# A change to a kernel

A Trainium2 kernel in Tile for eight cores. Each change is traced through the code before it is run; then its result is given, and at the end why.

## The reference

~~~python
import math
import jax, jax.numpy as jnp
from jax import lax
import numpy as np
D_MODEL = 1024
BATCH = 1
SEQ = 1024
DEPTH = 1
ATT_HEADS = 8
HEAD_DIM = 64
ATT_WIDTH = ATT_HEADS * HEAD_DIM
CONV_GROUPS = 8
CONV_WIDTH = D_MODEL - ATT_WIDTH
CONV_K = 3
FFN_CONV_K = 3
D_FF = 2816
Q_BLOCK = 128
RMS_EPS = 1e-6
IN_COLS = 3 * ATT_WIDTH + 3 * CONV_WIDTH + 2 * D_MODEL
IN_SPLITS = (ATT_WIDTH, 2 * ATT_WIDTH, 3 * ATT_WIDTH,
             3 * ATT_WIDTH + CONV_WIDTH, 3 * ATT_WIDTH + 2 * CONV_WIDTH,
             3 * ATT_WIDTH + 3 * CONV_WIDTH, 3 * ATT_WIDTH + 3 * CONV_WIDTH + D_MODEL)
kernel_name = "hybrid_stickbreak_shortconv_convffn"
def rms_norm(x, g):
    xf = x.astype(jnp.float32)
    var = jnp.mean(xf * xf, axis=-1, keepdims=True)
    return (xf * lax.rsqrt(var + RMS_EPS) * g.astype(jnp.float32)).astype(x.dtype)
def causal_dwconv(u, w):
    kw = w.shape[0]
    s = u.shape[1]
    up = jnp.pad(u, ((0, 0), (kw - 1, 0), (0, 0)))
    y = up[:, 0:s, :] * w[0]
    for i in range(1, kw):
        y = y + up[:, i:i + s, :] * w[i]
    return y
def stick_breaking_attention(q, k, v):
    _, _, s, dh = q.shape
    scale = 1.0 / math.sqrt(dh)
    outs = []
    for blk in range(s // Q_BLOCK):
        t0 = blk * Q_BLOCK
        t1 = t0 + Q_BLOCK
        qb = q[:, :, t0:t1]
        kb = k[:, :, :t1]
        vb = v[:, :, :t1]
        z = jnp.einsum("bhqd,bhkd->bhqk", qb, kb).astype(jnp.float32) * scale
        t_idx = t0 + jnp.arange(Q_BLOCK)[:, None]
        s_idx = jnp.arange(t1)[None, :]
        strict = s_idx < t_idx
        log_keep = jnp.where(strict, jax.nn.log_sigmoid(-z), 0.0)
        later = lax.cumsum(log_keep, axis=3, reverse=True) - log_keep
        w = jnp.where(strict, jnp.exp(jax.nn.log_sigmoid(z) + later), 0.0)
        outs.append(jnp.einsum("bhqk,bhkd->bhqd", w, vb.astype(jnp.float32)))
    return jnp.concatenate(outs, axis=2).astype(q.dtype)
def setup_float32(seed: int = 0) -> dict:
    key = jax.random.key(0)
    ks = jax.random.split(key, 14)
    f32 = jnp.float32
    def nrm(k, shape, fan_in):
        return jax.random.normal(k, shape, f32) * (fan_in ** -0.5)
    def gain(k):
        return 1.0 + 0.05 * jax.random.normal(k, (DEPTH, D_MODEL), f32)
    return {
        "x": jax.random.normal(ks[0], (BATCH, SEQ, D_MODEL), f32),
        "norm_mix_pre": gain(ks[1]),
        "w_in": nrm(ks[2], (DEPTH, D_MODEL, IN_COLS), D_MODEL),
        "conv_mix_w": nrm(ks[3], (DEPTH, CONV_K, CONV_WIDTH), CONV_K),
        "w_att_branch": nrm(ks[4], (DEPTH, ATT_WIDTH, D_MODEL), ATT_WIDTH),
        "w_conv_branch": nrm(ks[5], (DEPTH, CONV_WIDTH, D_MODEL), CONV_WIDTH),
        "w_out": nrm(ks[6], (DEPTH, D_MODEL, D_MODEL), D_MODEL),
        "norm_mix_post": gain(ks[7]),
        "norm_ffn_pre": gain(ks[8]),
        "w_up": nrm(ks[9], (DEPTH, D_MODEL, 2 * D_FF), D_MODEL),
        "conv_ffn_w": nrm(ks[10], (DEPTH, FFN_CONV_K, 2 * D_FF), FFN_CONV_K),
        "w_down": nrm(ks[11], (DEPTH, D_FF, D_MODEL), D_FF),
        "norm_ffn_post": gain(ks[12]),
    }
def reference_float32(x, norm_mix_pre, w_in, conv_mix_w, w_att_branch, w_conv_branch, w_out,
              norm_mix_post, norm_ffn_pre, w_up, conv_ffn_w, w_down, norm_ffn_post):
    b, s, _ = x.shape
    for l in range(DEPTH):
        h = rms_norm(x, norm_mix_pre[l])
        proj = h @ w_in[l]
        q, k, v, cb, cc, cx, g_att, g_conv = jnp.split(proj, IN_SPLITS, axis=-1)
        def heads(t):
            return t.reshape(b, s, ATT_HEADS, HEAD_DIM).transpose(0, 2, 1, 3)
        o = stick_breaking_attention(heads(q), heads(k), heads(v))
        y_att = o.transpose(0, 2, 1, 3).reshape(b, s, ATT_WIDTH) @ w_att_branch[l]
        y_conv = (cb * causal_dwconv(cc * cx, conv_mix_w[l])) @ w_conv_branch[l]
        merged = jax.nn.sigmoid(g_att) * y_att + jax.nn.sigmoid(g_conv) * y_conv
        x = x + rms_norm(merged @ w_out[l], norm_mix_post[l])
        h = rms_norm(x, norm_ffn_pre[l])
        u = causal_dwconv(h @ w_up[l], conv_ffn_w[l])
        a, g = jnp.split(u, 2, axis=-1)
        f = (jax.nn.gelu(g, approximate=True) * a) @ w_down[l]
        x = x + rms_norm(f, norm_ffn_post[l])
    return x
_drawn_inputs = setup_float32
def setup_float32(seed=0):
    import zlib
    import numpy as np
    out = dict(_drawn_inputs(seed))
    spreads = {}
    factors = {}
    for name, (base, spread) in spreads.items():
        noise = np.random.default_rng([zlib.crc32(name.encode()), seed]).standard_normal(out[name].shape)
        drawn = base * np.exp(spread * noise) if base else spread * noise
        out[name] = __import__('jax').numpy.asarray(drawn.astype(out[name].dtype))
    for name, factor in factors.items():
        out[name] = (out[name] * factor).astype(out[name].dtype)
    return out
def setup_inputs():
    return {k: jnp.asarray(v).astype(jnp.bfloat16) for k, v in setup_float32(0).items()}
def reference(**inputs):
    out = reference_float32(**{k: v.astype(jnp.float32) for k, v in inputs.items()})
    return jax.tree.map(lambda v: v.astype(jnp.bfloat16), out)
~~~

## The kernel

This version passes the check below. Lines that stand in the diff are not repeated here, as marked.

~~~python
# ... lines 1 to 3 stand in the diff
from concourse import masks
from concourse.libnrt import PhysicalAddress, get_dma_mask_from_physical, logical_to_physical_core_id
from concourse.replica_groups import get_hbm_peer
dt = mybir.dt
BF = dt.bfloat16
F32 = dt.float32
AF = mybir.ActivationFunctionType
ALU = mybir.AluOpType
ENG = mybir.EngineType
GROUPS = [list(range(8))]
# ... lines 14 to 26 stand in the diff
    x, w_in, w_up, w_down = ins["x"], ins["w_in"], ins["w_up"], ins["w_down"]
    out = outs[0]
    V, S, T, G = nc.vector, nc.scalar, nc.tensor, nc.gpsimd
    pid = nc.sync.partition_id()
    maskdram = nc.inline_tensor(
        np.array([[0.0] * 2 + [1.0] * 2] + [[1.0] * 4] * 7, dtype=np.float32), name="halo_mask")
    def after(later, earlier):
        tc.add_manual_dep(
            later.ins, earlier.ins.name,
            mybir.DependencyInfo(mybir.DependencyClass.Sync, mybir.DependencyReason.DATA),
            reason="pace the weight stream")
    def behind(later, earlier):
        tc.add_manual_dep(
            later.ins, earlier.ins.name,
            mybir.DependencyInfo(mybir.DependencyClass.NoSync, mybir.DependencyReason.DATA),
            reason="issue order")
        return later
    loads = []
    def wload(o, i, lag=4):
        d = nc.sync.dma_start(out=o, in_=i)
        if len(loads) >= lag:
            after(d, loads[-lag])
        loads.append(d)
        return d
    with tc.sbuf_pool(name="keep", bufs=1) as keep, tc.sbuf_pool(name="big", bufs=1) as big, \
            tc.psum_pool(name="ps", bufs=1) as ps:
        def bank(tag, bufs, dtype=F32, cols=512):
            return ps.tile([128, cols], dtype, tag=tag, bufs=bufs, name=tag)
        mm = lambda dtype=F32, cols=512: bank("mm", 1, dtype, cols)
        cur = [0]
        def at(off, shape, dtype, name):
            n = int(np.prod(shape[1:])) * (4 if dtype == F32 else 2)
            cur[0] = off + (n + 31) // 32 * 32
            return big.tile(shape, dtype, name=name, offset=off)
        nxt = lambda shape, dtype, name: at(cur[0], shape, dtype, name)
        R0, R1, R2 = 0, 16384, 32768
        hall = [[at(R0 + 8192 * h + 4096 * q, [128, 8, 4, 64], BF, f"hall{h}{q}") for q in range(2)] for h in range(2)]
        cur[0] = R1
        wT = [nxt([128, 8, 128], BF, f"wT{i}") for i in range(3)]
        xo = nxt([128, 1024], BF, "xo")
        R1b = cur[0]
        wT += [nxt([128, 8, 128], BF, f"wT{i}") for i in range(3, 5)]
        xn = nxt([128, 1024], BF, "xn")
        hmine = [[nxt([128, 4, 64], BF, f"hmine{h}{q}") for q in range(2)] for h in range(2)]
        cur[0] = R2
        wac = nxt([128, 8, 1024], BF, "wac")
        wo = nxt([128, 8, 1024], BF, "wo")
        wu = [nxt([128, 2, 8, 256 if j < 5 else 128], BF, f"wu{j}") for j in range(6)]
        wd = [nxt([128, 1024], BF, f"wd{j}") for j in range(11)]
        R4 = cur[0]
        qz = nxt([128, 1024], BF, "qz")
        kz = nxt([128, 1024], BF, "kz")
        vcb = nxt([128, 1024], BF, "vcb")
        vtok = nxt([128, 8, 128], BF, "vtok")
        cv = nxt([128, 1024], BF, "cv")
        ut = nxt([128, 1026], BF, "ut")
        es = [nxt([128, 512], F32, f"e{i}") for i in range(3)]
        sps = [nxt([128, 512], BF, f"sp{i}") for i in range(3)]
        ws = [nxt([128, 512], BF, f"w{i}") for i in range(3)]
        tss = [nxt([128, 512], BF, f"ts{i}") for i in range(2)]
        R5 = cur[0]
        xh = at(R1b + 4096, [4, 1024], BF, "xh")
        ident = keep.tile([128, 128], BF, name="ident")
        onesm = keep.tile([128, 128], BF, name="onesm")
        onesm4 = keep.tile([128, 128], BF, name="onesm4")
        g_postB = keep.tile([128, 8, NB], BF, name="g_postB")
        g_ffnB = keep.tile([128, 8, NB], BF, name="g_ffnB")
        pairm = keep.tile([128, 128], F32, name="pairm")
        vecs = keep.tile([128, 160], F32, name="vecs")
        epsc = keep.tile([128, 1], F32, name="epsc")
        xT = keep.tile([128, 2, 8, NB], BF, name="xT")
        x1T = keep.tile([128, 2, 8, NB], BF, name="x1T")
        h2 = [keep.tile([128, 2, 8, NB], BF, name=f"h2_{h}") for h in range(2)]
        frecv = [keep.tile([128, 512], BF, name=f"frecv{h}") for h in range(2)]
        x1tok = [keep.tile([128, 512], BF, name=f"x1tok{h}") for h in range(2)]
        g_fpost = keep.tile([128, 512], BF, name="g_fpost")
        oc = keep.tile([128, 1026], BF, name="oc")
        gs = keep.tile([128, 2, 1026], BF, name="gs")
        ocin = [keep.tile([128, 8, NB], BF, name=f"ocin{h}") for h in range(2)]
        gsin = [keep.tile([128, 2, 8, NB], BF, name=f"gsin{h}") for h in range(2)]
        ntri = keep.tile([128, 128], BF, name="ntri")
        nones = keep.tile([128, 128], BF, name="nones")
        m01 = keep.tile([128, 128], BF, name="m01")
        mneg = keep.tile([128, 128], BF, name="mneg")
        s1 = keep.tile([90, 128], BF, name="s1")
        s3 = keep.tile([3, 128], BF, name="s3")
        cmix = keep.tile([128, 3], F32, name="cmix")
        hm4 = keep.tile([4, 1], F32, name="hm4")
        ssq = keep.tile([128, 2], F32, name="ssq")
        rstd = keep.tile([128, 1], F32, name="rstd")
        s0 = keep.tile([8, 128], BF, name="s0")
        g_pre = keep.tile([128, 8], F32, name="g_pre")
        g_post = vecs[:, 8:16]
        g_ffn = vecs[:, 16:24]
        def cw(i, c):
            o = 24 + 33 * (c // 11) + 11 * i + c % 11
            return vecs[:, o:o + 1]
        apid = S.partition_id()
        nc.sync.dma_start(out=xo[0:64, :], in_=x[0, bass.ds(pid * 64, 64), :])
        S.dma_start(out=xo[64:128, :], in_=x[0, bass.ds(apid * 64 + 512, 64), :])
        S.preload_act_table_set("natural_log_exp_and_others")
        V.memset(s3[:], 0.0)
        V.memset(s1[:], 0.0)
        g8 = lambda nm: ins[nm][0].rearrange("(a b) -> a b", b=128)
        nc.sync.dma_start(out=s0[:], in_=g8("norm_mix_pre"))
        def win(t, half, c0, n):
            src = w_in[0].rearrange("(k p) c -> p k c", p=128)
            return wload(wT[t][:, :, half: half + n], src[:, :, bass.ds(c0, n)], lag=6)
        win(3, 0, pid * 128 + 3072, 128)
        win(4, 0, pid * 128 + 4096, 128)
        pb = pid % 2
        with tc.collective(replica_groups=GROUPS, shared_outs=[t[:] for hh in hall for t in hh], sems=4, stream="h") as cc:
            masks.make_identity(nc, ident[:])
            V.memset(epsc[:], EPS)
            V.memset(onesm[:], 1.0 / 1024)
            V.memset(onesm4[:], 1.0 / 4096)
            masks.make_lower_triangular(nc, ntri[:], val=-1.0, diag=True)
            G.memset(nones[:], -1.0)
            G.memset(m01[:], 1.0)
            G.affine_select(out=m01[:], in_=m01[:], pattern=[[1, 128]], compare_op=ALU.is_gt,
                            fill=0.0, base=0, channel_multiplier=-1)
            G.memset(mneg[:], 0.0)
            G.affine_select(out=mneg[:], in_=mneg[:], pattern=[[1, 128]], compare_op=ALU.is_gt,
                            fill=-1e30, base=0, channel_multiplier=-1)
            V.memset(oc[:, 0:2], 0.0)
            V.memset(ut[:, 0:2], 0.0)
            V.memset(qz[64:128, :], 0.0)
            V.memset(kz[64:128, :], 0.0)
            V.memset(vtok[:, :, 64:128], 0.0)
            V.memset(gs[:, :, 0:2], 0.0)
            pv0 = bank("av", 1, BF, 1024)
            T.transpose(pv0[:, 0:8], s0[:], ident[0:8, 0:8])
            V.tensor_copy(g_pre[:], pv0[:, 0:8])
            for h in range(2):
                R = slice(64 * h, 64 * h + 64)
                S.activation(xn[R, 0:512], xo[R, 0:512], AF.Square, accum_out=ssq[R, 0:1])
                V.scalar_tensor_tensor(xn[R, 512:1024], xo[R, 512:1024], 1.0, xo[R, 512:1024], op0=ALU.mult, op1=ALU.mult,
                                       accum_out=ssq[R, 1:2])
                V.tensor_tensor(rstd[R], ssq[R, 0:1], ssq[R, 1:2], op=ALU.add)
                S.activation(rstd[R], rstd[R], AF.Ln, bias=epsc[R], scale=1.0 / 1024)
                norm_exp = S.activation(rstd[R], rstd[R], AF.Exp, scale=-0.5)
                V.tensor_scalar(xn[R], xo[R], rstd[R], None, op0=ALU.mult)
                pt = mm(BF, 512)
                for k in range(8):
                    T.transpose(pt[:, k * 64:(k + 1) * 64], xn[R, k * 128:(k + 1) * 128], ident[R, R])
                for q in range(2):
                    hm = V.tensor_tensor(hmine[h][q][:], pt[:, 256 * q:256 * q + 256].rearrange("p (k t) -> p k t", t=64),
                                         g_pre[:, 4 * q:4 * q + 4].unsqueeze(2).to_broadcast([128, 4, 64]), op=ALU.mult)
                    inc = cc.remote_dma_broadcast_einops(
                        hall[h][q][:].rearrange("p r k t -> p r (k t)"), hmine[h][q][:].rearrange("p k t -> p (k t)"),
                        remote_sem=cc.sems[2 * h + q], repeat="R p f -> S p R f")
            for h in range(2):
                for q in range(2):
                    cc.wait_inc(cc.sems[2 * h + q], inc, acquire=[hall[h][q][:]])
        scratch = bank("av", 1)
        for _ in range(10):
            T.matmul(scratch[:, 0:256], hmine[0][0][:, 0:2, :].rearrange("p a b -> p (a b)"),
                     hmine[0][0][:].rearrange("p a b -> p (a b)"), start=True, stop=True)
        def small_vectors():
            pv = mm(BF, 1024)
            T.transpose(pv[:, 0:90], s1[:], ident[0:90, 0:90])
            T.transpose(pv[:, 156:159], s3[:], ident[0:3, 0:3])
            d = V.tensor_copy(vecs[:, 0:90], pv[:, 0:90])
            tc.add_manual_dep(d.ins, hm.ins.name, mybir.DependencyInfo(
                mybir.DependencyClass.NoSync, mybir.DependencyReason.DATA), reason="behind the first norm")
# ... lines 192 to 197 stand in the diff
        win(0, 0, pid * 64, 64)
        win(0, 64, pid * 64 + 512, 64)
        win(2, 0, pid * 64 + 2048, 64)
        win(2, 64, pid * 64 + 2560, 64)
        gpid = G.partition_id()
        G.dma_start(out=xh[0:2, :], in_=x[0, bass.ds((gpid * 64 + 1022) % 1024, 2), :])
        G.dma_start(out=xh[2:4, :], in_=x[0, bass.ds(gpid * 64 + 510, 2), :])
        G.dma_start(out=hm4[:], in_=maskdram[bass.ds(gpid, 1), :].rearrange("a b -> b a"))
        G.dma_start(out=s1[8:16, :], in_=g8("norm_mix_post"))
        G.dma_start(out=s1[16:24, :], in_=g8("norm_ffn_pre"))
        G.dma_start(out=s3[:, 64:128], in_=ins["conv_mix_w"][0, :, :])
        cfw = ins["conv_ffn_w"][0].rearrange("i (c b) -> i c b", b=128)
        gpb = gpid % 2
        for part in range(2):
            for i in range(3):
                c0 = 24 + 33 * part + 11 * i
                G.dma_start(out=s1[c0:c0 + 11, :], in_=cfw[i, bass.ds(gpb * 11 + 22 * part, 11), :])
        for r in range(0, 8, 2):
            wload(wac[0:64, r:r + 2, :], ins["w_att_branch"][0].rearrange("(r c) n -> c r n", c=64)[:, r:r + 2, :])
            wload(wac[64:128, r:r + 2, :], ins["w_conv_branch"][0].rearrange("(r c) n -> c r n", c=64)[:, r:r + 2, :])
        for b in range(2):
            wload(g_fpost[64 * b:64 * b + 64, :],
                  ins["norm_ffn_post"][0:1, 512 * b:512 * b + 512].to_broadcast([64, 512]))
        for k in range(8):
            wload(wo[:, k, :], ins["w_out"][0].rearrange("(k p) n -> p k n", p=128)[:, k, :])
        upv = w_up[0].rearrange("(k p) c -> p k c", p=128)
        for j in range(6):
            n = 256 if j < 5 else 128
            for part in range(2):
                for kk in range(0, 8, 4):
# ... lines 228 to 254 stand in the diff
            with tc.collective(replica_groups=GROUPS, shared_outs=[gsin[h][:]], sems=1, stream=f"g{h}") as cc:
                inc = 0
                for gi in range(2):
                    inc += cc.remote_dma_broadcast_einops(
                        gsin[h][:, gi], overlap(gs[:, gi], 512 * h, 8, 64, NB),
                        remote_sem=cc.sems[0], rearrange="R p S f -> S p R f")
                cc.wait_inc(cc.sems[0], inc, acquire=[gsin[h][:]])
        def exchange_heads(h):
            with tc.collective(replica_groups=GROUPS, shared_outs=[ocin[h][:]], sems=1, stream=f"o{h}") as cc:
                inc = cc.remote_dma_broadcast_einops(
                    ocin[h][:], overlap(oc[:], 512 * h, 8, 64, NB),
# ... lines 266 to 279 stand in the diff
            V.tensor_copy(vtok[:, 4 * h:4 * h + 4, 0:64], pvt[:, 0:256].rearrange("p (j d) -> p j d", d=64))
        last_exp, att_set = [None], []
        rs_set, rs_ops, gelus = [], [], []
        def table_set(name, *earlier):
            d = S.preload_act_table_set(name)
# ... lines 285 to 304 stand in the diff
                sp = rot(sps, "sp")
# ... lines 306 to 342 stand in the diff
            V.tensor_scalar(c, ut[H, t0:t0 + 512], cmix[H, 0:1], None, op0=ALU.mult)
            V.scalar_tensor_tensor(c, ut[H, t0 + 1:t0 + 513], cmix[H, 1:2], c, op0=ALU.mult, op1=ALU.add)
            V.scalar_tensor_tensor(c, ut[H, t0 + 2:t0 + 514], cmix[H, 2:3], c, op0=ALU.mult, op1=ALU.add)
            V.tensor_tensor(oc[H, 2 + t0:514 + t0], c, vcb[H, t0:t0 + 512], op=ALU.mult)
        def residual():
            behind(V.tensor_scalar(xh[:], xh[:], hm4[:], None, op0=ALU.mult), last_exp[0])
            pr = mm(BF, 1024)
# ... lines 350 to 355 stand in the diff
            V.tensor_copy(xT[:, :, :, 0:2], pr2[:, 0:32].rearrange("p (k h t) -> p h k t", h=2, t=2))
        def newton_rsqrt(ms, n):
            v, y, t = [keep.tile([128, NB], F32, name=f"rs{i}", tag=f"rs{i}", bufs=1)[:, 0:n] for i in range(3)]
            V.tensor_scalar(v, ms, EPS, None, op0=ALU.add)
            V.tensor_scalar(y.bitcast(dt.int32), v.bitcast(dt.int32), -0.5, 1597463007.0, op0=ALU.mult, op1=ALU.add)
            for _ in range(3):
                V.scalar_tensor_tensor(t, v, -0.5, y, op0=ALU.mult, op1=ALU.mult)
                V.tensor_tensor(t, t, y, op=ALU.mult)
                V.scalar_tensor_tensor(y, t, 1.5, y, op0=ALU.add, op1=ALU.mult)
            return y
        def rsqrt(ms, n, scale=1.0):
            r = keep.tile([128, NB], F32, name="r", tag="r", bufs=4)[:, 0:n]
# ... lines 368 to 374 stand in the diff
                for c in range(4):
                    ct = 4 * b + c
                    for r in range(8):
                        T.matmul(ya[:, c * NB:(c + 1) * NB], wac[0:64, r, ct * 128:(ct + 1) * 128], ocin[h][0:64, r, :],
# ... lines 379 to 390 stand in the diff
                for b in range(2):
                    for c in range(4):
                        ct = 4 * b + c
# ... lines 394 to 410 stand in the diff
                V.tensor_tensor(a[:], m2g[:, cs, :], r1.unsqueeze(1).to_broadcast([128, 4, NB]), op=ALU.mult)
# ... lines 412 to 461 stand in the diff
        fj = nxt([128, 512], BF, "fj")
        cur[0] = R4
        yos = [nxt([128, 512], BF, f"yo{h}") for h in range(2)]
        yts = [nxt([128, 512], F32, f"yt{h}") for h in range(2)]
        fsend = [nxt([128, 512], BF, f"fsend{h}") for h in range(2)]
        cur[0] = R5
# ... lines 468 to 473 stand in the diff
            p = bank(tag, bufs)
            ts = []
            for part in (1, 0):
                u = p[:, part * 2 * NB: (part + 1) * 2 * NB].rearrange("p (s t) -> p s t", t=NB)
                for k in range(8):
                    T.matmul(u, wu[j // 2][:, part, k, (j % 2) * 128:(j % 2) * 128 + 128],
                             h2[h][:, :, k, :], start=(k == 0), stop=(k == 7))
            for part in (1, 0):
                ct = 11 * part + j
                u = p[:, part * 2 * NB: (part + 1) * 2 * NB].rearrange("p (s t) -> p s t", t=NB)
                t0 = t0s[c2["t"] % NT0][:]
                c2["t"] += 1
                S.activation(t0, u[:, :, 0:64], AF.Copy, scale=cw(0, ct))
# ... lines 487 to 496 stand in the diff
                b = k // 4
                T.transpose(px[64 * b:64 * b + 64, 128 * (k % 4):128 * (k % 4) + 128], x1T[:, h, k, 2:NB], ident[:])
# ... lines 499 to 513 stand in the diff
            V.tensor_tensor(yts[h][:], f[:], g_fpost[:], op=ALU.mult)
            S.activation(fj[:, 256:512], f[:, 256:512], AF.Square, accum_out=fs[:, 1:2])
            pm = mm()
            for i in range(2):
                T.matmul(pm[:, 0:1], pairm[:], fs[:, i:i + 1], start=(i == 0), stop=(i == 1))
            fr = rsqrt(pm[:, 0:1], 1) if h == 1 else newton_rsqrt(pm[:, 0:1], 1)
            V.scalar_tensor_tensor(yos[h][:], yts[h][:], fr, x1tok[h][:], op0=ALU.mult, op1=ALU.add)
        def send(h):
            with tc.collective(replica_groups=GROUPS, shared_outs=[yall[h][0][:], yall[h][1][:]], sems=2,
                               stream=f"y{h}") as cc:
                for arm in tc.SwitchCoreId([ENG.Pool], n=128):
                    r = arm.logical % 8
                    dst = logical_to_physical_core_id(arm.logical - r, arm.node_id_4)
                    pa = PhysicalAddress.from_phys(dst, node_id=arm.node_id_4)
                    cc.remote_dma(yall[h][r // 4][:, r % 4, :], yos[h][:], remote_sem=cc.sems[r // 4], pid=pa.pnc,
                                  routing_id=pa.rid, dma_engine_mask=get_dma_mask_from_physical(int(arm), dst))
                    if r == 0:
                        for g in range(2):
# ... lines 532 to 553 stand in the diff
~~~

## The check

Each version is built for the chip and then run in the instruction-level simulator with its race detector on. The run must end, and the outputs must be finite and agree with the reference within bounds. A version can fail by a data race, a semaphore race, a deadlock, NaN or inf, wrong values, a read of memory that it has not written, or a refusal by the build. The simulator fills memory that was never written with NaN and refuses most reads of bytes that still belong to an earlier tile. Tile gives a tile its slot at its first write; tiles of one tag take their slots in the order in which the code first writes them, while other ready work may be reordered; a deadlock over slots is found when the kernel is built. The race detector takes semaphore waits and drains, with what follows from them, as order. Queue order serves between TensorE's matmuls and transposes, except in the row-tile case below; on another engine it does not order a compute instruction's write after an earlier compute instruction's read, whatever the distance. It also counts as data races, when nothing orders them, two engines on one PSUM bank and 32-partition quadrant, reads included; two matmuls from different row tiles of one tiling mode into one bank and quadrant; and two Pool instructions in which different Q7 cores both read or both write the same 16 partitions, the cores being counted from each operand's start partition. A wait on an engine's compute instruction covers its earlier compute instructions. Most reads of SBUF or PSUM bytes last written under another tensor's name are refused, padding included.

## Change 1, to the kernel above

~~~diff
--- before.py
+++ after.py
@@ -1,3 +1,4 @@
+import itertools
 import numpy as np
 import concourse.bass as bass
 from concourse import mybir
@@ -14,13 +15,14 @@
 EPS = 1e-6
 NB = 66
 NT0 = 18
+NGL = 4
 def input_shard_spec():
     return {"conv_mix_w": (None, None, ("core_a", "core_b", "hbm")), "w_down": (None, "hbm", None)}
 def overlap(ap2d, col0, n, stride, width):
     part = list(ap2d.ap)[0]
     return bass.AP(ap2d.tensor, ap2d.offset + col0, [list(part), [stride, n], [1, width]])
 def kernel(tc, ins, outs):
-    with tc.manual_schedule(engines={ENG.Pool, ENG.SP}):
+    with tc.manual_schedule(engines={ENG.Pool, ENG.SP, ENG.PE}):
         body(tc, ins, outs)
 def body(tc, ins, outs):
     nc = tc.nc
@@ -192,6 +194,7 @@
             V.tensor_copy(cmix[:], pv[:, 156:159])
             V.tensor_scalar(g_postB[:], g_post.unsqueeze(2).to_broadcast([128, 8, NB]), 0.5, None, op0=ALU.mult)
             V.tensor_copy(g_ffnB[:], g_ffn.unsqueeze(2).to_broadcast([128, 8, NB]))
+            yield
         d = win(1, 0, pid * 64 + 1024, 64)
         after(d, hm)
         win(1, 64, pid * 64 + 1536, 64)
@@ -228,27 +231,39 @@
                     wload(wu[j][:, part, kk:kk + 4], upv[:, kk:kk + 4, bass.ds(pb * 1408 + 2816 * part + 256 * j, n)])
         for j in range(11):
             wload(wd[j][:], w_down[0, 128 * j:128 * (j + 1), :])
-        early = ["m", "m", "mm"]
-        def proj(t, h):
-            if early:
-                tag = early[0]
-                early.append(early.pop(0))
-                p = bank(tag, 2 if tag == "m" else 1)
-            else:
-                p = mm()
-            for k in range(8):
+        NBUF = {"mm": 1, "z": 2, "P": 2, "av": 1, "m": 2}
+        def proj_part(p, t, h, ks):
+            for k in ks:
                 T.matmul(p[:].rearrange("p (r t) -> p r t", t=64), wT[t][:, k, :], hall[h][k // 4][:, :, k % 4, :],
                          start=(k == 0), stop=(k == 7))
+        def proj(t, h, tag):
+            p = bank(tag, NBUF[tag])
+            for k in range(0, 8, 2):
+                proj_part(p, t, h, (k, k + 1))
+                yield
             return p
+        def run(*gens):
+            for g in gens:
+                for _ in g:
+                    pass
+        def weave(main, *fill):
+            it = itertools.chain(*fill)
+            for n in main:
+                for _ in range(n):
+                    next(it, None)
+            run(it)
         cnt = {"e": 0, "sp": 0, "w": 0, "ts": 0}
         def rot(lst, key):
             cnt[key] += 1
             return lst[(cnt[key] - 1) % len(lst)]
         gate_ops, gate_set = [], []
-        def gates(h):
+        def gates(h, tag):
+            ps = [bank(tag, 2) for _ in range(2)]
+            for q in range(2):
+                for gi in range(2):
+                    proj_part(ps[gi], 3 + gi, h, range(4 * q, 4 * q + 4))
             for gi in range(2):
-                p = proj(3 + gi, h)
-                g = S.activation(gs[:, gi, 2 + 512 * h: 514 + 512 * h], p[:], AF.Tanh, scale=0.5)
+                g = S.activation(gs[:, gi, 2 + 512 * h: 514 + 512 * h], ps[gi][:], AF.Tanh, scale=0.5)
                 behind(g, gate_set[0])
                 gate_ops.append(g)
         def exchange_gates(h):
@@ -266,14 +281,15 @@
                     remote_sem=cc.sems[0], rearrange="R p S f -> S p R f")
                 cc.wait_inc(cc.sems[0], inc, acquire=[ocin[h][:]])
         L, H = slice(0, 64), slice(64, 128)
-        def qkv(h):
+        def qkv(h, tags):
             t0 = 512 * h
             c = slice(t0, t0 + 512)
-            p = proj(0, h)
+            p = yield from proj(0, h, tags[0])
             S.mul(qz[L, c], p[L, :], 0.125)
             V.tensor_copy(kz[L, c], p[H, :])
-            p = proj(1, h)
+            p = yield from proj(1, h, tags[1])
             V.tensor_copy(vcb[:, c], p[:])
+            yield
             pvt = mm(BF, 512)
             for j in range(4):
                 T.transpose(pvt[:, j * 64:(j + 1) * 64], vcb[L, t0 + 128 * j: t0 + 128 * (j + 1)], ident[0:64, 0:64])
@@ -285,20 +301,20 @@
             for e in earlier:
                 behind(d, e)
             return d
-        def attention(h):
+        def attention(h, u):
             t0 = 512 * h
             top = 4 * h + 3
             av = bank("av", 1)
-            prev = None
-            for i in range(top, -1, -1):
+            N = top + 1
+            sps_, ws_, zs_, prevs = {}, {}, {}, {0: None}
+            def geom(n):
+                i = top - n
                 c0 = max(0, 128 * (i - 4 * h))
-                diag = i >= 4 * h
-                n = 512 - c0
-                cs = slice(c0, 512)
-                ki = kz[:, 128 * i:128 * (i + 1)]
-                qi = qz[:, t0 + c0: t0 + 512]
+                return i, c0, slice(c0, 512), i >= 4 * h
+            def score(n):
+                i, c0, cs, diag = geom(n)
                 z = bank("z", 2)
-                T.matmul(z[:, cs], ki, qi, start=True, stop=True)
+                T.matmul(z[:, cs], kz[:, 128 * i:128 * (i + 1)], qz[:, t0 + c0: t0 + 512], start=True, stop=True)
                 e = rot(es, "e")
                 behind(S.activation(e[:, cs], z[:, cs], AF.Exp), att_set[0])
                 S.activation(e[:, cs], e[:, cs], AF.Ln, bias=1.0)
@@ -306,37 +322,61 @@
                 V.scalar_tensor_tensor(sp[:, cs], e[:, cs], 40.0, z[:, cs], op0=ALU.min, op1=ALU.max)
                 if diag:
                     V.tensor_tensor(sp[:, c0:c0 + 128], sp[:, c0:c0 + 128], m01[:], op=ALU.mult)
-                P = bank("P", 2)
-                T.matmul(P[:, cs], ki, qi, start=True, stop=False)
-                if diag:
-                    T.matmul(P[:, c0:c0 + 128], ident[:], mneg[:], start=False, stop=False)
-                if prev is not None:
-                    pc = max(0, 128 * (i + 1 - 4 * h))
-                    T.matmul(P[:, pc:512], nones[:], prev[:, pc:512], start=False, stop=False)
-                T.matmul(P[:, cs], ntri[:], sp[:, cs], start=False, stop=True)
-                w = rot(ws, "w")
-                last_exp[0] = S.activation(w[:, cs], P[:, cs], AF.Exp)
-                vi = vtok[:, i, :]
-                if diag:
-                    T.matmul(av[:, c0:c0 + 128], vi, w[:, c0:c0 + 128], start=(i == top), stop=False)
-                    if n > 128:
-                        T.matmul(av[:, c0 + 128:512], vi, w[:, c0 + 128:512], start=False, stop=(i == 0))
-                else:
-                    T.matmul(av[:], vi, w[:], start=False, stop=(i == 0))
-                if i > 0:
+                sps_[n] = sp
+                if n < N - 1:
+                    prev = prevs[n]
                     if prev is None:
-                        prev = sp
+                        prevs[n + 1] = sp
                     else:
                         nt = rot(tss, "ts")
                         pc = max(0, 128 * (i + 1 - 4 * h))
                         V.tensor_tensor(nt[:, pc:512], prev[:, pc:512], sp[:, pc:512], op=ALU.add)
                         if pc > c0:
                             V.tensor_copy(nt[:, c0:pc], sp[:, c0:pc])
-                        prev = nt
+                        prevs[n + 1] = nt
+            def weigh0(n):
+                i, c0, cs, diag = geom(n)
+                P = bank("P", 2)
+                T.matmul(P[:, cs], kz[:, 128 * i:128 * (i + 1)], qz[:, t0 + c0: t0 + 512], start=True, stop=False)
+                if diag:
+                    T.matmul(P[:, c0:c0 + 128], ident[:], mneg[:], start=False, stop=False)
+                if prevs[n] is not None:
+                    pc = max(0, 128 * (i + 1 - 4 * h))
+                    T.matmul(P[:, pc:512], nones[:], prevs[n][:, pc:512], start=False, stop=False)
+                return P
+            def weigh1(n, P):
+                i, c0, cs, diag = geom(n)
+                T.matmul(P[:, cs], ntri[:], sps_[n][:, cs], start=False, stop=True)
+                w = rot(ws, "w")
+                last_exp[0] = S.activation(w[:, cs], P[:, cs], AF.Exp)
+                ws_[n] = w
+            def values(n):
+                i, c0, cs, diag = geom(n)
+                vi, w = vtok[:, i, :], ws_[n]
+                if diag:
+                    T.matmul(av[:, c0:c0 + 128], vi, w[:, c0:c0 + 128], start=(n == 0), stop=False)
+                    if c0 < 384:
+                        T.matmul(av[:, c0 + 128:512], vi, w[:, c0 + 128:512], start=False, stop=(i == 0))
+                else:
+                    T.matmul(av[:], vi, w[:], start=False, stop=(i == 0))
+            score(0)
+            score(1)
+            yield u[0]
+            for n in range(N):
+                P = weigh0(n)
+                yield u[1]
+                weigh1(n, P)
+                if n + 2 < N:
+                    score(n + 2)
+                if n:
+                    values(n - 1)
+                yield u[2]
+            yield u[3]
+            values(N - 1)
             V.tensor_copy(oc[0:64, 2 + t0:2 + t0 + 512], av[0:64, :])
-        def conv(h):
+        def conv(h, tag):
             t0 = 512 * h
-            p = proj(2, h)
+            p = yield from proj(2, h, tag)
             c = cv[H, t0:t0 + 512]
             V.tensor_copy(c, p[0:64, :])
             V.tensor_tensor(ut[H, 2 + t0:514 + t0], p[H, :], c, op=ALU.mult)
@@ -350,6 +390,7 @@
             for k in range(8):
                 T.transpose(pr[:, k * 128:(k + 1) * 128], xo[:, k * 128:(k + 1) * 128], ident[:])
             V.tensor_copy(xT[:, :, :, 2:NB], pr[:].rearrange("p (k h t) -> p h k t", h=2, t=64))
+            yield
             pr2 = mm(BF, 1024)
             for k in range(8):
                 T.transpose(pr2[:, k * 4:(k + 1) * 4], xh[:, k * 128:(k + 1) * 128], ident[0:4, 0:4])
@@ -368,7 +409,7 @@
             behind(S.activation(r, ms, AF.Ln, bias=epsc[:], scale=scale), rs_set[-1])
             rs_ops.append(S.activation(r, r, AF.Exp, scale=-0.5))
             return r
-        def mid(h):
+        def mid(h, u):
             mg = keep.tile([128, 8, NB], BF, name=f"mg{h}")
             for b in range(2):
                 ya, yc = bank("m", 2), bank("m", 2)
@@ -379,12 +420,14 @@
                                  start=(r == 0), stop=(r == 7))
                         T.matmul(yc[:, c * NB:(c + 1) * NB], wac[64:128, r, ct * 128:(ct + 1) * 128], ocin[h][64:128, r, :],
                                  start=(r == 0), stop=(r == 7))
+                    yield u[0]
                 v3 = lambda p: p[:, 0:4 * NB].rearrange("p (c t) -> p c t", t=NB)
                 t1 = keep.tile([128, 4, NB], BF, name="t1", tag="t1", bufs=2)
                 t2 = keep.tile([128, 4, NB], BF, name="t2", tag="t2", bufs=2)
                 for gi, (t, y) in enumerate(((t1, ya), (t2, yc))):
                     V.scalar_tensor_tensor(t[:], gsin[h][:, gi, 4 * b:4 * b + 4, :], 1.0, v3(y), op0=ALU.add, op1=ALU.mult)
                 V.tensor_tensor(mg[:, 4 * b:4 * b + 4, :], t1[:], t2[:], op=ALU.add)
+            yield u[1]
             m2 = [bank("m", 2), bank("m", 2)]
             ms, ms2 = [m[:, 5 * NB:6 * NB] for m in m2]
             for kb in range(2):
@@ -394,17 +437,23 @@
                         for k in range(4 * kb, 4 * kb + 4):
                             T.matmul(m2[b][:, c * NB:(c + 1) * NB], wo[:, k, ct * 128:(ct + 1) * 128], mg[:, k, :],
                                      start=(k == 0 and c == 0), stop=(k == 7 and c == 3))
+                    yield u[2]
             m2g = keep.tile([128, 8, NB], F32, name="m2g", tag="m2g", bufs=1)
+            sqs = []
             for b in range(2):
                 sq = keep.tile([128, 4 * NB], BF, name="sq", tag="sq", bufs=2)
                 S.activation(sq[:], m2[b][:, 0:4 * NB], AF.Square)
                 V.tensor_tensor(m2g[:, 4 * b:4 * b + 4, :], m2[b][:, 0:4 * NB].rearrange("p (c t) -> p c t", t=NB),
                                 g_postB[:, 4 * b:4 * b + 4, :], op=ALU.mult)
+                sqs.append(sq)
+            yield u[3]
+            for b in range(2):
                 for c in range(4):
-                    T.matmul(ms, onesm4[:], sq[:, c * NB:(c + 1) * NB],
+                    T.matmul(ms, onesm4[:], sqs[b][:, c * NB:(c + 1) * NB],
                              start=(b == 0 and c == 0), stop=(b == 1 and c == 3))
             r1 = rsqrt(ms, NB)
             x1h = x1T[:, h]
+            sqs = []
             for b in range(2):
                 a = keep.tile([128, 4, NB], BF, name="aa", tag="aa", bufs=2)
                 cs = slice(4 * b, 4 * b + 4)
@@ -412,50 +461,47 @@
                 V.tensor_tensor(x1h[:, cs, :], a[:], xT[:, h, cs, :], op=ALU.add)
                 sq = keep.tile([128, 4, NB], BF, name="sq", tag="sq", bufs=2)
                 S.activation(sq[:], x1h[:, cs, :], AF.Square)
+                sqs.append(sq)
+            yield u[4]
+            for b in range(2):
                 for c in range(4):
-                    T.matmul(ms2, onesm[:], sq[:, c, :],
+                    T.matmul(ms2, onesm[:], sqs[b][:, c, :],
                              start=(b == 0 and c == 0), stop=(b == 1 and c == 3))
             r2 = rsqrt(ms2, NB)
             hg = keep.tile([128, 8, NB], BF, name="hg", tag="hg", bufs=1)
             V.tensor_tensor(hg[:], x1h, g_ffnB[:], op=ALU.mult)
             V.tensor_tensor(h2[h][:, 0], hg[:], r2.unsqueeze(1).to_broadcast([128, 8, NB]), op=ALU.mult)
+            to_pair(h2[h][:, 1], h2[h][:, 0], f"h2_{h}")
         def to_pair(dst, src, name):
             with tc.collective(replica_groups=GROUPS, shared_outs=[dst], sems=1, stream=name) as cc:
                 for arm in tc.SwitchCoreId([ENG.Pool], n=128):
                     peer = get_hbm_peer(arm.pa)
                     cc.remote_dma(dst, src, remote_sem=cc.sems[0], pid=peer.peer_pid,
                                   routing_id=peer.peer_routing_id, dma_engine_mask=peer.peer_dma_mask)
-                cc.wait_inc(cc.sems[0], 16, acquire=[dst], expected_ns=1500)
+                cc.wait_inc(cc.sems[0], 16, acquire=[dst])
         gate_set.append(table_set("exp_and_others", norm_exp))
-        gates(0)
-        gates(1)
+        gates(0, "m")
+        gates(1, "z")
         att_set.append(table_set("natural_log_exp_and_others", *gate_ops))
         rs_set.append(att_set[0])
-        qkv(0)
+        run(qkv(0, ("mm", "P")))
         exchange_gates(0)
         exchange_gates(1)
-        attention(0)
-        small_vectors()
-        conv(0)
-        qkv(1)
+        weave(attention(0, (2, 1, 2, 1)), qkv(1, ("m", "m")), small_vectors(), conv(0, "mm"))
         exchange_heads(0)
         behind(V.tensor_tensor(pairm[:, 0:64], ident[:, 0:64], ident[:, 64:128], op=ALU.add), last_exp[0])
         V.tensor_scalar(pairm[:, 64:128], pairm[:, 0:64], 1.0 / 1024, None, op0=ALU.mult)
         V.tensor_copy(pairm[:, 0:64], pairm[:, 64:128])
-        residual()
-        early.clear()
-        mid(0)
-        to_pair(h2[0][:, 1], h2[0][:, 0], "h2a")
-        attention(1)
-        conv(1)
+        def spread(gen, n):
+            for k in gen:
+                for _ in range(1 + n * (k or 0)):
+                    yield
+        weave(attention(1, (2, 2, 1, 1)), conv(1, "mm"), residual(), spread(mid(0, (0, 1, 0, 2, 3)), 1))
         exchange_heads(1)
         yall = [[at(R0 + 8192 * h + 4096 * g, [128, 4, 512], BF, f"yall{h}{g}") for g in range(2)] for h in range(2)]
         for h in range(2):
             for g in range(2):
                 G.memset(yall[h][g][:], 0.0)
-        mid(1)
-        to_pair(h2[1][:, 1], h2[1][:, 0], "h2b")
-        gelu_set = table_set("gelu_apprx_tanh_and_others", last_exp[0], *rs_ops)
         cur[0] = R1b
         pT = [nxt([128, 11, 2, 64], BF, f"pT{h}") for h in range(2)]
         gls = [nxt([128, 2, 64], BF, f"gl{i}") for i in range(4)]
@@ -468,6 +514,7 @@
         t0s = [nxt([128, 2, 64], F32, f"t0_{i}") for i in range(NT0)]
         tags = [("mm", 1), ("z", 2), ("P", 2), ("av", 1), ("z", 2), ("P", 2)]
         c2 = {"u": 0, "t": 0, "g": 0}
+        gelu_set, pend = [], []
         def up(j, h):
             tag, bufs = tags[c2["u"] % 6]
             c2["u"] += 1
@@ -487,10 +534,15 @@
                 V.scalar_tensor_tensor(t0, u[:, :, 1:65], cw(1, ct), t0, op0=ALU.mult, op1=ALU.add)
                 V.scalar_tensor_tensor(t0, u[:, :, 2:66], cw(2, ct), t0, op0=ALU.mult, op1=ALU.add)
                 ts.append(t0)
-            gl = gls[c2["g"] % 4][:]
+            gl = gls[c2["g"] % NGL][:]
             c2["g"] += 1
-            gelus.append(behind(S.activation(gl, ts[0], AF.Gelu_apprx_tanh), gelu_set))
-            V.tensor_tensor(pT[h][:, j], gl, ts[1], op=ALU.mult)
+            def finish():
+                gelus.append(behind(S.activation(gl, ts[0], AF.Gelu_apprx_tanh), gelu_set[0]))
+                V.tensor_tensor(pT[h][:, j], gl, ts[1], op=ALU.mult)
+            if gelu_set:
+                finish()
+            else:
+                pend.append(finish)
         def tokens(h):
             px = mm(BF, 512)
             for k in range(8):
@@ -499,15 +551,24 @@
             V.tensor_copy(x1tok[h][:], px[:])
         def down(h):
             fp, f = bank("m", 2), bank("m", 2)
-            for slot, acc in ((1, fp), (0, f)):
-                for j in range(11):
+            def part(slot, js):
+                for j in js:
                     for b in range(2):
-                        T.matmul(acc[64 * b:64 * b + 64, :], pT[h][:, j, slot], wd[j][:, 512 * b:512 * (b + 1)],
+                        T.matmul((f, fp)[slot][64 * b:64 * b + 64, :], pT[h][:, j, slot], wd[j][:, 512 * b:512 * (b + 1)],
                                  start=(j == 0), stop=(j == 10 and slot == 1))
-                if slot == 1:
-                    S.copy(fsend[h][:, 0:256], fp[:, 0:256])
-                    V.tensor_copy(fsend[h][:, 256:512], fp[:, 256:512])
-                    to_pair(frecv[h][:], fsend[h][:], f"f{h}")
+                    yield
+            cutat = 11 if h == 0 else 8
+            yield from part(1, range(cutat))
+            if h == 1:
+                yield from part(0, range(cutat))
+                yield from part(1, range(cutat, 11))
+            S.copy(fsend[h][:, 0:256], fp[:, 0:256])
+            V.tensor_copy(fsend[h][:, 256:512], fp[:, 256:512])
+            to_pair(frecv[h][:], fsend[h][:], f"f{h}")
+            yield from part(0, range(11) if h == 0 else range(cutat, 11))
+            if h == 0:
+                yield
+                yield
             T.matmul(f[:], ident[:], frecv[h][:], start=False, stop=True)
             fs = keep.tile([128, 2], F32, name=f"fs{h}")
             S.activation(fj[:, 0:256], f[:, 0:256], AF.Square, accum_out=fs[:, 0:1])
@@ -532,22 +593,38 @@
                             n = sum(get_dma_mask_from_physical(
                                 logical_to_physical_core_id(arm.logical + 4 * g + q, arm.node_id_4), dst).bit_count()
                                 for q in range(4))
-                            cc.wait_inc(cc.sems[g], n, acquire=[yall[h][g][:]], expected_ns=1500)
+                            cc.wait_inc(cc.sems[g], n, acquire=[yall[h][g][:]])
             for g in range(2):
                 for b in range(2):
                     o = out[0, 512 * h + 256 * g:512 * h + 256 * g + 256, 512 * b:512 * (b + 1)].rearrange(
                         "(r t) c -> t r c", t=64)
                     nc.sync.dma_start(out=o, in_=yall[h][g][64 * b:64 * b + 64, :, :])
+        def ups(h, js):
+            for j in js:
+                up(j, h)
+                yield
+        ua = ups(0, range(11))
+        for _ in range(3):
+            next(ua)
+        for n in mid(1, (0, 1, 0, 1, 2)):
+            for _ in range(n):
+                next(ua)
+        gelu_set.append(table_set("gelu_apprx_tanh_and_others", last_exp[0], *rs_ops))
+        for p in pend:
+            p()
+        run(ua)
+        def tail0():
+            tokens(0)
+            yield from down(0)
+            send(0)
+        da = tail0()
         for j in range(11):
-            up(j, 0)
-        for j in range(6):
             up(j, 1)
-        tokens(0)
-        down(0)
-        send(0)
-        for j in range(6, 11):
-            up(j, 1)
+            if j >= 2:
+                for _ in range(3):
+                    next(da, None)
+        run(da)
         rs_set.append(table_set("natural_log_exp_and_others", *gelus))
         tokens(1)
-        down(1)
+        run(down(1))
         send(1)
~~~

### Trace

1. Hunks in order.
 - `import itertools`; `NGL = 4`; PE joins Pool and SP in `manual_schedule`.
 - `small_vectors` becomes a generator (one `yield`); it writes vecs, cmix, g_postB and g_ffnB from a "mm" bank.
 - `proj` takes a tag and yields per two k; `run` and `weave` are added; `gates` uses two "m" or two "z" banks.
 - `qkv`, `conv`, `residual` and `mid` become generators; `mid` keeps its squares in `sqs` and calls `to_pair`.
 - `attention` is split into `score`, `weigh0`, `weigh1` and `values`; it touches z, P, av, es (3), sps (3), ws (3) and tss (2).
 - Call order: qkv(1) and conv(0) fill attention(0); conv(1), residual and mid(0) fill attention(1).
 - `expected_ns` is dropped from two waits.
 - `up` defers its gelu through `pend`; `down` is cut into parts; the tail weaves ups with down(0).

2. Do PSUM tags with PE in code order form a cycle? The banks are mm 1 + z 2 + P 2 + av 1 + m 2 = 8. During attention(0), qkv(1) takes m, m, then mm for pvt; small_vectors takes mm; conv(0) takes mm. `itertools.chain` runs these one after another, and attention itself uses only z, P and av. Each mm tile is fully written and its V or S reader is emitted before the next mm tile. In attention(1), mid(0) holds ya and yc and frees them by V reads before `m2`. No slot waits for a later PE instruction.

3. `gates`: does `ps = [...]` hide the pool? The name is local to `gates`, while `bank` reads the `ps` of `body`. The two banks get k 0..3, then k 4..7, with start at k==0 and stop at k==7, each group in its own bank. Sound.

4. Is cmix written before its readers? The chain places small_vectors before conv(0), and conv alone reads cmix. g_postB and g_ffnB are read in mid, later still. Closed by the argument order in `weave`.

5. Deferred gelus. Three ups precede mid(1). `mid(1, (0, 1, 0, 1, 2))` yields 0 eight times, then 1, 0 four times, 1, 2: four more ups, seven in all. They hold 14 of `t0s`, below NT0 = 18. The gl tiles repeat after four, but `finish` writes gl and reads it at once, in pend order. No live tile is overwritten. `j`, `h`, `ts` and `gl` are locals of each `up` call, so the closures keep the right values.

6. `sqs` in mid: two sq tiles with bufs=2, the second pair written after the ms matmuls are emitted. The rotation holds.

7. `down(1)`: slot 1 j 0..7, slot 0 j 0..7, slot 1 j 8..10, slot 0 j 8..10. fp and f are separate banks, each started at j==0, and the ident matmul closes f. The sums are complete. The wait on sems[0] of `to_pair` still has its count 16; only a time estimate left it.

8. Attention rotations. Schedule: score(0), score(1); then at step n: weigh0(n), weigh1(n), score(n+2), values(n-1).
 - sps, 3 slots: step 1 calls score(3), which takes the slot of sp(0). sp(0) is also `prevs[1]`, last read by weigh0(1), already emitted, and by score(1). Fine.
 - ws, 3 slots: w(n-1) is read after w(n) is written, another slot. Fine.
 - z, 2 slots: z(n+2) follows the V read of z(n). Fine.

9. tss, still `for i in range(2)`. Score(n) for n ≥ 1 takes `nt = rot(tss, "ts")` and sets `prevs[n + 1]`. Does `prevs[n]` survive until weigh0(n)?
 - h = 0, N = 4: score(1) takes tss[0] = prevs[2]; score(2) takes tss[1] = prevs[3]; score(3) fails `n < N - 1`. weigh0(2) and weigh0(3) read intact tiles. The count is now 2.
 - h = 1, N = 8: score(1) takes tss[0] = prevs[2]. Step 0: score(2) takes tss[1] = prevs[3]. Step 1: score(3) reads prevs[3] and takes tss[0] as prevs[4]. Step 2: weigh0(2) runs `T.matmul(P[:, pc:512], nones[:], prevs[n][:, pc:512], ...)` with prevs[2], the same tss[0].

10. Does anything place weigh0(2) before that write? `rot` returns the same tile object, and the V write precedes the matmul in code order, so the tracked dependency makes the matmul wait for the new sum. There is no race, only the wrong generation. In general step n writes prevs[n+3] over prevs[n+1], before weigh0(n+1). The last such write is score(6) at step 4, prevs[7] over prevs[5]. weigh0(2) to weigh0(5) are hit; weigh0(6) and weigh0(7) are not, since score(7) writes nothing.

11. Size. At n = 2, i = 5, pc = 256: query columns 256..511. The right sum is sp of blocks 7 and 6; the tile holds also blocks 5 and 4. For query 768, the first of block 6, all nearby keys lie in block 5. The extra term subtracts softplus over up to 256 keys, near 0.8 each, about 200 in the exponent, so its weights become 0 where the nearest key should hold a large share. Likewise n = 3 (block 5 queries on block 4 keys) and n = 4 (block 4 queries on block 3 keys). Deep in a block the weights on earlier blocks are negligible anyway, so the damage sits in the first few rows of token blocks 4, 5 and 6, on every head. The exponent only gets more negative, hence finite.

12. Forecast. Tags, semaphores, deferred tiles and bank use close by the lines quoted. The certain fault, on every schedule, is the two-slot tss under a score that runs two blocks ahead: attention output is lost at the starts of three query blocks. All values stay finite and ordered, so the expected failure is a mismatch with the reference; the only doubt is how loose the bounds are, as few rows suffer.

Verdict before the run: it gives wrong values (chance of passing: 8 in 100).

### Result

The version gave wrong values.

~~~text
AssertionError: relative error 3.207016e-02 > 2e-2
assert 0.032070157648908595 < 0.02
~~~

## Trying a fix

Steps 9 to 11 already found this fault: the two-slot `tss` lets `score(n + 2)` overwrite `prevs[n + 1]` before `weigh0(n + 1)` reads it. The relative error 3.207016e-02 against 2e-2 fits finite damage confined to few rows. A third slot, placed over the spent `wT[3]`, cures it without enlarging the layout.

~~~diff
--- before.py
+++ after.py
@@ -89,4 +89,5 @@
         R5 = cur[0]
         xh = at(R1b + 4096, [4, 1024], BF, "xh")
+        tss.append(at(R1b, [128, 512], BF, "ts2"))
         ident = keep.tile([128, 128], BF, name="ident")
         onesm = keep.tile([128, 128], BF, name="onesm")
~~~

With three slots `prevs[n + 3]` shares its tile with `prevs[n]`, whose last reader `weigh0(n)` stands before `score(n + 2)`; the count carried over from head half 0 changes nothing. The new tile covers 1024 bytes at R1b: `wT[3]` is last read in `gates`, `xh` starts 4096 bytes further, and `pT` is first written after attention(1). Tile orders these uses, and no space is added. The remaining risk is a second numeric fault hidden by the first. Chance of passing: 90 in 100.

The patched version passed the check.

The run confirms that a third generation of `tss` cures the fault: the outputs now agree within the bounds, though the patched version was not run on a chip. Nothing of the change is given up. Two orders are new: the first write of `ts2` comes after the reads of `wT[3]` in `gates`, and the first write of `pT[0]`, which lies on the same bytes, comes after the last use of `ts2` in attention(1). Both look back at work that stands earlier in the code. What the try calls head half 0 is the first half of the queries, `h = 0`, of the core's one head. No second fault showed.

## Why change 1 failed

The deciding rule is code order over a reused tile: Tile makes a reader wait for the latest write that stands before it in the code, so a sum made too early is read in an orderly way and is still the wrong one. The loop before the change was safe with two tiles, because P's matmul read `prev` before the next sum was made.

By the code, a chip would compute the same wrong sums: the accesses are ordered, only the generation is wrong.

The trace in hindsight. Steps 9 and 10 decided it: the slots of `tss` were run by hand through attention(1), and `weigh0(2)` was found reading the tile that `score(3)` had rewritten. The list of hit calls in step 10 holds on a recount, as do the columns that step 11 gives for block 5. The size of the extra exponent in step 11 was an estimate, and how far the bound would tolerate a few bad rows was left open; the measured error settles that the bound is exceeded. The count of 14 deferred `t0s` in step 5 also holds, and the patched version passed with `NT0` left at 18. No second fault was named, and none appeared.

To carry over. When a loop is software-pipelined so that a producer runs further ahead of its reader, recount every hand-rotated buffer list over the longest loop: the write of a later generation must come, in code order, after the last read of the one it replaces.
